# A change to a kernel

A Trainium2 kernel in Tile for eight cores. Each change is traced through the code before it is run; then its result is given, and at the end why.

## The inputs

From the reference program:

~~~python
D_MODEL = 1024
BATCH = 1
SEQ = 512
DEPTH = 2
MEM_LEN = 256
D_POOL = D_MODEL // 2
POOL_WINDOWS = (2, 4, 8, 16)
N_POOL_GROUPS = len(POOL_WINDOWS)
POOL_GROUP_DIM = D_POOL // N_POOL_GROUPS
D_SG = D_MODEL // 2
N_SG_HEADS = 4
SG_HEAD_DIM = D_SG // N_SG_HEADS
CHUNK = 128
D_CONV = D_MODEL
CONV_WIDTH = 3
N_XHEADS = 4
XHEAD_DIM = D_MODEL // N_XHEADS
N_GROUPS = 4
EXPERTS_PER_GROUP = 8
N_EXPERTS = N_GROUPS * EXPERTS_PER_GROUP
TOP_K_INNER = 2
D_EXPERT = 512
DISPATCH_BLOCK = 128
N_EVEN = (DEPTH + 1) // 2
N_ODD = DEPTH // 2
ALPHA = (2.0 * DEPTH) ** 0.25
BETA = (8.0 * DEPTH) ** -0.25
LN_EPS = 1e-5
kernel_name = "hybrid_pool_sgate_shortconv_hmoe_deepnorm"
_drawn_inputs = setup_float32
def setup_float32(seed: int = 0) -> dict:
    key = jax.random.key(0)
    ks = iter(jax.random.split(key, 40))
    f32 = jnp.float32
    D = D_MODEL
    def nrm(shape, scale):
        return jax.random.normal(next(ks), shape, f32) * scale
    d_in_even = D_POOL + 2 * D_SG
    return {
        "x": nrm((BATCH, SEQ, D), 1.0),
        "mem": nrm((BATCH, MEM_LEN, D), 1.0),
        "w_in_even": nrm((N_EVEN, D, d_in_even), D ** -0.5),
        "w_pool": nrm((N_EVEN, N_POOL_GROUPS, POOL_GROUP_DIM, POOL_GROUP_DIM), POOL_GROUP_DIM ** -0.5),
        "pool_scale": 1.0 + nrm((N_EVEN, D_POOL), 0.1),
        "ln_v_g": 1.0 + nrm((N_EVEN, D_SG), 0.02),
        "ln_v_b": nrm((N_EVEN, D_SG), 0.02),
        "w_spatial": nrm((N_EVEN, N_SG_HEADS, CHUNK, CHUNK), CHUNK ** -0.5),
        "b_spatial": 1.0 + nrm((N_EVEN, N_SG_HEADS, CHUNK), 0.1),
        "w_out_even": nrm((N_EVEN, D_POOL + D_SG, D), (D_POOL + D_SG) ** -0.5 * BETA),
        "w_in_odd": nrm((N_ODD, D, 3 * D_CONV), D ** -0.5),
        "conv_w": nrm((N_ODD, D_CONV, CONV_WIDTH), CONV_WIDTH ** -0.5),
        "conv_b": nrm((N_ODD, D_CONV), 0.02),
        "w_out_odd": nrm((N_ODD, D_CONV, D), D_CONV ** -0.5 * BETA),
        "wq_x": nrm((DEPTH, D, D), D ** -0.5),
        "wk_x": nrm((DEPTH, D, D), D ** -0.5),
        "wv_x": nrm((DEPTH, D, D), D ** -0.5 * BETA),
        "wo_x": nrm((DEPTH, D, D), D ** -0.5 * BETA),
        "ln_g": 1.0 + nrm((DEPTH, 3, D), 0.02),
        "ln_b": nrm((DEPTH, 3, D), 0.02),
        "wr_group": nrm((DEPTH, D, N_GROUPS), D ** -0.5),
        "br_group": nrm((DEPTH, N_GROUPS), 0.01),
        "wr_expert": nrm((DEPTH, N_GROUPS, D, EXPERTS_PER_GROUP), D ** -0.5),
        "br_expert": nrm((DEPTH, N_GROUPS, EXPERTS_PER_GROUP), 0.01),
        "w1": nrm((DEPTH, N_EXPERTS, D, D_EXPERT), D ** -0.5),
        "w3": nrm((DEPTH, N_EXPERTS, D, D_EXPERT), D ** -0.5),
        "w2": nrm((DEPTH, N_EXPERTS, D_EXPERT, D), D_EXPERT ** -0.5 * BETA),
    }
def setup_float32(seed=0):
    import zlib
    import numpy as np
    out = dict(_drawn_inputs(seed))
    spreads = {}
    factors = {'ln_v_g': 24.374,
     'ln_v_b': 22.972,
     'conv_b': 5.206,
     'br_group': 47.615,
     'br_expert': 7.54,
     'b_spatial': 3.417}
    for name, (base, spread) in spreads.items():
        noise = np.random.default_rng([zlib.crc32(name.encode()), seed]).standard_normal(out[name].shape)
        drawn = base * np.exp(spread * noise) if base else spread * noise
        out[name] = __import__('jax').numpy.asarray(drawn.astype(out[name].dtype))
    for name, factor in factors.items():
        out[name] = (out[name] * factor).astype(out[name].dtype)
    return out
def setup_inputs():
    return {k: jnp.asarray(v).astype(jnp.bfloat16) for k, v in setup_float32(0).items()}
~~~

## The kernel

This version passes the check below. Parts that the changes do not touch are left out, as marked.

~~~python
# ... lines 1 to 3 stand in the diff
BF = mybir.dt.bfloat16
F32 = mybir.dt.float32
AF = mybir.ActivationFunctionType
ALU = mybir.AluOpType
AX = mybir.AxisListType
GROUP = [list(range(8))]
ALPHA = float((2.0 * 2) ** 0.25)
EPS = 1e-5
CAP = 96
LIMIT = CAP
NSLOT = 4 * CAP
WIN = (2, 4, 8, 16)
RING = 10
def input_shard_spec():
    a = ("core_a", "core_b", "hbm")
    return {
        "w1": (None, a, None, None),
        "w3": (None, a, None, None),
        "w2": (None, a, None, None),
        "wk_x": (None, None, a),
        "wv_x": (None, None, a),
        "wr_group": (None, a, None),
# ... lines 26 to 56 stand in the diff
        run(tc, ins, outs, env, cnt, flag, False)
        most = nc.values_load(flag[0:1, 0:1], min_val=0, max_val=512)
        with tc.If(most > LIMIT):
            run(tc, ins, outs, env, cnt, flag, True)
# ... lines 61 to 67 stand in the diff
            tc.sbuf_pool(name="ring" + sfx, bufs=RING) as rpool, \
            tc.sbuf_pool(name="act" + sfx, bufs=1) as apool, \
            tc.sbuf_pool(name="act2" + sfx, bufs=2) as bpool, \
            tc.psum_pool(name="ps" + sfx, bufs=7) as pspool, \
            tc.psum_pool(name="wps" + sfx, bufs=1) as wpsum:
        def ps(name):
            return pspool.tile([128, 512], F32, tag="ps", name=name)
        def psb(name):
            return pspool.tile([128, 1024], BF, tag="ps", name=name)
        plan = []
        def add(key, src):
# ... lines 79 to 92 stand in the diff
                two("woo", ins["w_out_odd"][0])
            two(f"wq{l}", ins["wq_x"][l])
            two(f"wo{l}", ins["wo_x"][l])
            for e in range(5):
                if e < 4:
                    add(f"w1{l}{e}", ins["w1"][l, e].rearrange("(k p) f -> p k f", p=128))
                    add(f"w3{l}{e}", ins["w3"][l, e].rearrange("(k p) f -> p k f", p=128))
                if e > 0 and not dense:
                    add(f"w2{l}{e - 1}", ins["w2"][l, e - 1].rearrange("(k p) f -> p k f", p=128))
            for e in range(4 if dense else 0):
                add(f"w2{l}{e}", ins["w2"][l, e].rearrange("(k p) f -> p k f", p=128))
# ... lines 104 to 110 stand in the diff
        def load_next():
# ... lines 112 to 118 stand in the diff
                k = src.shape[1]
# ... lines 120 to 131 stand in the diff
                if hist:
                    after(d, hist[-1], False)
                if state["dep"] is not None:
                    after(d, state["dep"])
                    state["dep"] = None
                hist.append(d)
            wt[key] = v
        wkv1 = apool.tile([128, 2, 8, 128], BF, name="wkv1")
        late = {"odd": [(wkv1[:, j], ins[nm][1].rearrange("(p k) f -> p k f", k=8)) for j, nm in enumerate(("wk_x", "wv_x"))]}
        def pump():
            while state["nxt"] <= state["target"] and state["nxt"] < state["done"] + RING:
                load_next()
                for o_, i_ in late.get(order[state["nxt"] - 1], ()):
                    d = nc.sync.dma_start(out=o_, in_=i_)
                    after(d, hist[-3])
                    after(d, hist[-1], False)
                    hist.append(d)
        def permit(key, dep=None):
            state["target"] = order.index(key)
            state["dep"] = dep
            pump()
        order = [k for k, _ in plan]
        def done(key):
            assert order[state["done"]] == key, (order[state["done"]], key)
# ... lines 156 to 196 stand in the diff
        V.memset(onesd[:], 1.0 / 1024.0)
# ... lines 198 to 203 stand in the diff
        for l in range(2):
            G.dma_start(out=wrm[:, l, 4:36].rearrange("p (g e) -> p g e", g=4), in_=ins["wr_expert"][l].rearrange("g p e -> p g e"))
        G.dma_start(out=br[:, :, 0:4], in_=ins["br_group"].rearrange("(o l) g -> o l g", o=1))
        G.dma_start(out=br[:, :, 4:36], in_=ins["br_expert"].rearrange("(o l) g e -> o l (g e)", o=1))
        cwb = cpool.tile([128, 4], BF, name="cwb")
        G.dma_start(out=cwb[:, 0:3], in_=ins["conv_w"][0])
        G.dma_start(out=cwb[:, 3:4], in_=ins["conv_b"].rearrange("o p -> p o"))
        wr = cpool.tile([128, 8, 72], BF, name="wr")
        warmps = wpsum.tile([128, 512], F32, name="warmps")
        def warm(n, dep):
            sync = dep is not None and dep.ins.engine != mybir.EngineType.PE
            for i in range(n):
# ... lines 216 to 231 stand in the diff
            return vec[:, 48 + (l * 3 + i) * 8:48 + (l * 3 + i) * 8 + 8]
        def bc(ap, n):
            return ap.unsqueeze(2).to_broadcast([ap.shape[0], ap.shape[1], n])
        last = {}
        def h4(p):
            return p[:, 0:256].rearrange("p (k t) -> p k t", k=4)
        def mm_2(wfun, rhs, name):
            out = [ps(name) for _ in range(2)]
            for hf in range(2):
                mm_t(h4(out[hf]), lambda k, m: wfun(k, m + 4 * hf), rhs, 8, 4)
            return [h4(o) for o in out]
        def mm_t(out3, wfun, rhs, nk, nm):
            for m in range(nm):
                for k in range(nk):
                    last["mm"] = PE.matmul(out3[:, m, :], lhsT=wfun(k, m), rhs=rhs(k), start=(k == 0), stop=(k == nk - 1))
        def v8(p):
            return p[:, 0:512].rearrange("p (k t) -> p k t", k=8)
        def wsel(a, b):
            return lambda k, m: (wt[a] if m < 4 else wt[b])[:, k, (m % 4) * 128:(m % 4) * 128 + 128]
        lnd = {}
        def layer_norm(mix, x32, l, i):
            yb = apool.tile([128, 8, 64], BF, tag="lnyb", name="lnyb")
            y = apool.tile([128, 8, 64], F32, tag="lny", name="lny")
            sq = apool.tile([128, 8, 64], BF, tag="lnsq", name="lnsq")
            hs = (slice(0, 4), slice(4, 8))
            for j, h in enumerate(hs):
                dyb = V.scalar_tensor_tensor(out=yb[:, h], in0=x32[:, h], scalar=ALPHA, in1=mix[j], op0=ALU.mult, op1=ALU.add)
                S.activation(sq[:, h], yb[:, h], AF.Square)
            for j, h in enumerate(hs):
                after(V.scalar_tensor_tensor(out=y[:, h], in0=x32[:, h], scalar=ALPHA, in1=mix[j], op0=ALU.mult, op1=ALU.add), dyb, False)
            st, st2 = ps("lnst"), ps("lnst2")
# ... lines 263 to 266 left out
            warm(3, d)
            lnd["pe"] = d
            mu2 = bpool.tile([128, 64], F32, tag="lnm", name="lnm")
            S.activation(mu2[:], st[:, 0:64], AF.Square)
            var = bpool.tile([128, 64], F32, tag="lnv", name="lnvar")
            g, b = lng(l, i), lnb(l, i)
            d = V.tensor_tensor(out=y[:], in0=y[:], in1=st[:, 0:64].unsqueeze(1).to_broadcast([128, 8, 64]), op=ALU.subtract)
            V.scalar_tensor_tensor(out=var[:], in0=st2[:, 0:64], scalar=EPS, in1=mu2[:], op0=ALU.add, op1=ALU.subtract)
            S.activation(var[:], var[:], AF.Ln)
            S.activation(var[:], var[:], AF.Exp, scale=-0.5)
            warm(2, d)
            xo = bpool.tile([128, 8, 64], F32, tag="x32", name="x32")
            xb = bpool.tile([128, 8, 64], BF, tag="xb", name="xb")
            parts = ((V, slice(0, 5)), (G, slice(5, 8)))
            for E, h in parts:
                d = E.tensor_tensor(out=y[:, h], in0=y[:, h], in1=bc(g[:, h], 64), op=ALU.mult)
                if E is V:
                    warm(2, d)
            for E, h in parts:
                n = h.stop - h.start
                d = E.tensor_tensor(out=y[:, h], in0=y[:, h], in1=var[:].unsqueeze(1).to_broadcast([128, n, 64]), op=ALU.mult)
                if E is V:
                    warm(2, d)
            for E, h in reversed(parts):
# ... lines 291 to 355 stand in the diff
            p = ps("kps")
            for k in range(8):
                d = PE.matmul(p[:, 0:256], lhsT=w[:, 0, k, :], rhs=memT[:, k, :], start=(k == 0), stop=(k == 7))
                if dep is not None:
                    after(d, dep, False)
            for t in range(2):
                for k in range(8):
# ... lines 363 to 393 stand in the diff
        def attention(l, xb):
            pq = mm_2(wsel(f"wq{l}0", f"wq{l}1"), lambda k: xb[:, k, :], "pq")
            done(f"wq{l}0")
            done(f"wq{l}1")
            qT = apool.tile([128, 8, 64], BF, tag="qT", name="qT")
            pe = apool.tile([128, 2, 256], BF, tag="pe", name="pe")
            pT = apool.tile([128, 2, 2, 128], BF, tag="pT", name="pT")
            oT = apool.tile([128, 8, 64], BF, tag="oT", name="oT")
            for g in range(2):
                V.tensor_scalar(qT[:, 4 * g:4 * g + 4], pq[g], 1.0 / 16.0, None, ALU.mult)
            pss = [ps("psc") for _ in range(2)]
            for g in range(2):
                for hh in range(2):
                    h = 2 * g + hh
                    for j in range(2):
                        d = PE.matmul(pss[g][hh * 64:hh * 64 + 64, 0:256], lhsT=qT[:, 2 * h + j, :], rhs=kv[:, 2 * h + j, 0:256], start=(j == 0), stop=(j == 1))
            warm(2, d)
            px = [ps("px") for _ in range(2)]
            ex, mxs = [], []
            for g in range(2):
                mx = bpool.tile([128, 3], F32, tag="mx", name="mx")
                V.reduce_max(mx[:, 0:1], pss[g][:, 0:256], AX.X, negate=True)
                ex.append(S.activation(pe[:, g, :], pss[g][:, 0:256], AF.Exp, bias=mx[:, 0:1], accum_out=mx[:, 1:2]))
                mxs.append(mx)
            warm(2, ex[0])
            for g in range(2):
                mx = mxs[g]
                V.reciprocal(mx[:, 2:3], mx[:, 1:2])
                dr = bpool.tile([128, 128], BF, tag="dr", name="dr")
                V.tensor_scalar(dr[:], ident[:], mx[:, 2:3], None, ALU.mult)
                pt = ps("pt")
# ... lines 425 to 427 left out
                if g == 0:
                    S.activation(pT[:, g], ptv, AF.Copy)
                else:
                    V.tensor_copy(out=pT[:, g], in_=ptv)
            for g in range(2):
                po = ps("po")
                for hh in range(2):
                    h = 2 * g + hh
                    for j in range(2):
                        for t in range(2):
                            d = PE.matmul(h4(po)[:, 2 * hh + j, :], lhsT=kv[:, 2 * h + j, 256 + t * 128:384 + t * 128], rhs=pT[:, g, t, hh * 64:hh * 64 + 64], start=(t == 0), stop=(t == 1))
                            after(d, dpt, False)
                if g == 0:
                    S.activation(oT[:, 0:4], h4(po), AF.Copy)
# ... lines 442 to 444 left out
            for g in range(2):
                for hf in range(2):
                    for k in range(4 * g, 4 * g + 4):
                        for m in range(4):
                            PE.matmul(h4(px[hf])[:, m, :], lhsT=wf(k, m + 4 * hf), rhs=oT[:, k, :], start=(k == 0 and m == 0), stop=(k == 7), skip_group_check=True)
            done(f"wo{l}0")
            done(f"wo{l}1")
            return [h4(p) for p in px]
        def share_router():
            with tc.collective(replica_groups=GROUP, shared_outs=[wr[:]], sems=1) as cc:
                inc = cc.remote_dma_broadcast_einops(wr[:], wrm[:].rearrange("p l e -> p (l e)"), remote_sem=cc.sems[0], repeat="R p f -> S p R f")
                cc.wait_inc(cc.sems[0], inc, acquire=[wr[:]])
        def moe(l, xb):
            ptx = [psb("ptx") for _ in range(2)]
            for pc_ in range(2):
                for k in range(2 * pc_, 2 * pc_ + 2):
                    for h in range(2):
                        dtr = PE.transpose(ptx[pc_][h * 64:h * 64 + 64, (k % 2) * 128:(k % 2) * 128 + 128], xb[:, h * 4 + k, :], ident[:])
            xtok = apool.tile([128, 512], BF, tag="xtok", name="xtok")
            for pc_ in range(2):
                S.activation(xtok[:, pc_ * 256:pc_ * 256 + 256], ptx[pc_][:, 0:256], AF.Copy)
            pr = ps("pr")
            for h in range(2):
                after(PE.matmul(pr[h * 64:h * 64 + 64, 0:36], lhsT=ones[0:1, 0:64], rhs=br[:, l, :], start=True, stop=False), lnd["pe"], False)
            for k in range(8):
                for h in range(2):
                    dpr = PE.matmul(pr[h * 64:h * 64 + 64, 0:36], lhsT=xb[:, k, :], rhs=wr[:, k, l * 36:l * 36 + 36], start=False, stop=(k == 7))
                    after(dpr, dtr, False)
            warm(4, dpr)
            gm = bpool.tile([128, 4], F32, tag="gm", name="gm")
# ... lines 475 to 500 left out
            xall = apool.tile([128, 2, 8, 256], BF, tag="xall", name="xall")
            gall = apool.tile([128, 8, 32], F32, tag="gall", name="gall")
            mall = apool.tile([128, 8, 32], BF, tag="mall", name="mall")
            with tc.collective(replica_groups=GROUP, shared_outs=[xall[:], gall[:], mall[:]], sems=4) as cc:
                i0 = cc.remote_dma_broadcast_einops(xall[:, 0], xtok[:, 0:256], remote_sem=cc.sems[0], repeat="R p f -> S p R f")
                i3 = cc.remote_dma_broadcast_einops(mall[:], sel[:], remote_sem=cc.sems[3], repeat="R p f -> S p R f")
                i2 = cc.remote_dma_broadcast_einops(xall[:, 1], xtok[:, 256:512], remote_sem=cc.sems[2], repeat="R p f -> S p R f")
                i1 = cc.remote_dma_broadcast_einops(gall[:], gt[:], remote_sem=cc.sems[1], repeat="R p f -> S p R f")
                cc.wait_inc(cc.sems[3], i3, acquire=[mall[:]])
                cc.wait_inc(cc.sems[0], i0, acquire=[xall[:, 0]])
                cc.wait_inc(cc.sems[2], i2, acquire=[xall[:, 1]])
                cc.wait_inc(cc.sems[1], i1, acquire=[gall[:]])
# ... lines 513 to 567 left out
                py = [ps("py") for _ in range(2)]
# ... lines 569 to 623 left out
        def moe_dense(l, xb, gt):
            xTd = apool.tile([128, 8, 512], BF, tag="xall", name="xTd")
            gall = apool.tile([128, 8, 32], F32, tag="gall", name="gall")
            with tc.collective(replica_groups=GROUP, shared_outs=[xTd[:], gall[:]], sems=2) as cc:
                i0 = cc.remote_dma_broadcast_einops(xTd[:], xb[:].rearrange("p k t -> p (k t)"), remote_sem=cc.sems[0], repeat="R p f -> S p R f")
                i1 = cc.remote_dma_broadcast_einops(gall[:], gt[:], remote_sem=cc.sems[1], repeat="R p f -> S p R f")
                cc.wait_inc(cc.sems[0], i0, acquire=[xTd[:]])
                cc.wait_inc(cc.sems[1], i1, acquire=[gall[:]])
# ... lines 632 to 636 left out
            for e in range(4):
# ... lines 638 to 643 left out
                for f in range(4):
# ... lines 645 to 652 left out
                    V.tensor_tensor(out=sl[:], in0=sl[:], in1=pw[1][:], op=ALU.mult)
                    V.tensor_tensor(out=hd[:, e * 4 + f, :], in0=sl[:], in1=gb[:], op=ALU.mult)
                done(f"w1{l}{e}")
                done(f"w3{l}{e}")
            def piece(q):
                bk = [ps("psct") for _ in range(2)]
                for dt in range(2):
                    d0 = (2 * q + dt) * 128
                    for j in range(16):
                        d = PE.matmul(bk[dt][:], lhsT=wt[f"w2{l}{j // 4}"][:, j % 4, d0:d0 + 128], rhs=hd[:, j, :], start=(j == 0), stop=(j == 15))
                return bk, d
            res = combine(l, piece, lambda out, in_: V.tensor_copy(out=out, in_=in_))
            for e in range(4):
                done(f"w2{l}{e}")
            return res
        def combine(l, piece, evac):
# ... lines 669 to 671 left out
            with tc.collective(replica_groups=GROUP, shared_outs=[rcv], sems=4) as cc:
                incs = []
                for q in range(4):
# ... lines 675 to 677 left out
                    incs.append(cc.remote_dma_broadcast_einops(rcv[:, q], stg[:, q].rearrange("p s k t -> p s (k t)"), remote_sem=cc.sems[q], rearrange="R p S f -> S p R f"))
                for q in range(4):
                    cc.wait_inc(cc.sems[q], incs[q], acquire=[rcv[:, q]])
            px = [ps("pff") for _ in range(2)]
            for q in range(4):
                for r in range(8):
                    d = PE.matmul(px[q // 2][:, (q % 2) * 128:(q % 2) * 128 + 128], lhsT=ident[:], rhs=rcv[:, q, r, :], start=(r == 0), stop=(r == 7))
                    if q == 0 and r == 0:
                        after(d, dps, False)
                if q == 1:
                    warm(4, d)
            if l == 0:
                permit("woo0", dst)
            return [h4(p) for p in px]
        x32, xb = layer_norm(mix, x32[:], 0, 0)
        share_router()
        x32, xb = layer_norm(attention(0, xb), x32[:], 0, 1)
        mo = moe(0, xb)
        x32, xb = layer_norm(mo, x32[:], 0, 2)
        xTall = apool.tile([128, 8, 512], BF, tag="xall", name="xTall")
        kvm1 = kv_part(wkv1, lnd["pe"])
        with tc.collective(replica_groups=GROUP, shared_outs=[xTall[:], kv[:]], sems=2) as cc:
            i0 = cc.remote_dma_broadcast_einops(xTall[:], xb[:].rearrange("p k t -> p (k t)"), remote_sem=cc.sems[0], repeat="R p f -> S p R f")
            i1 = cc.remote_dma_broadcast_einops(kv[:], kvm1[:], remote_sem=cc.sems[1], repeat="R p f -> S p R f")
            cc.wait_inc(cc.sems[0], i0, acquire=[xTall[:]])
            cc.wait_inc(cc.sems[1], i1, acquire=[kv[:]])
        xTr = xTall[:].rearrange("p r (k t) -> p k r t", k=8)
        diag = apool.tile([128, 3, 128], BF, name="diag")
        cwf = cpool.tile([128, 4], F32, name="cwf")
        after(V.tensor_copy(out=cwf[:], in_=cwb[:]), lnd["d"], False)
        for j in range(3):
            V.tensor_scalar(diag[:, j, :], ident[:], cwf[:, j:j + 1], None, ALU.mult)
        zcp = apool.tile([128, 514], BF, name="zcp")
        after(V.memset(zcp[:, 0:2], 0.0), lnd["d"], False)
        warm(5, lnd["d"])
        pin = [ps("pin") for _ in range(3)]
        def channel_mm(j, ks):
            for k in ks:
                d = PE.matmul(pin[j][:].rearrange("p (r t) -> p r t", r=8), lhsT=wt["odd"][:, j, k, :], rhs=xTr[:, k], start=(k == 0), stop=(k == 7))
                if j == 0 and k == 0:
                    permit("wq10", d)
            return d
        channel_mm(0, range(8))
        channel_mm(1, range(8))
        d = channel_mm(2, range(4))
        cgT = apool.tile([128, 512], F32, name="cgT")
        S.activation(cgT[:], pin[0][:], AF.Copy)
        V.tensor_tensor(out=zcp[:, 2:514], in0=cgT[:], in1=pin[1][:], op=ALU.mult)
        pcv = ps("pcv")
        for j in range(3):
            dcv = PE.matmul(pcv[:], lhsT=diag[:, j, :], rhs=zcp[:, j:j + 512], start=(j == 0), stop=(j == 2))
            after(dcv, d, False)
        for k in range(4, 8):
            d = PE.matmul(pin[2][:].rearrange("p (r t) -> p r t", r=8), lhsT=wt["odd"][:, 2, k, :], rhs=xTr[:, k], start=False, stop=(k == 7))
            after(d, dcv, False)
# ... lines 733 to 739 stand in the diff
        with tc.collective(replica_groups=GROUP, shared_outs=[gT[:]], sems=1) as cc:
            i0 = cc.remote_dma_broadcast_einops(gT[:], gS[:], remote_sem=cc.sems[0], rearrange="R p S f -> S p R f")
            cc.wait_inc(cc.sems[0], i0, acquire=[gT[:]])
        warm(6, dgS)
        mix = mm_2(wsel("woo0", "woo1"), lambda k: gT[:, k, :], "mix1")
        done("woo0")
        done("woo1")
        x32, xb = layer_norm(mix, x32[:], 1, 0)
        x32, xb = layer_norm(attention(1, xb), x32[:], 1, 1)
        x32, xb = layer_norm(moe(1, xb), x32[:], 1, 2)
        otok = apool.tile([128, 1024], BF, tag="xw", name="otok")[0:64]
        for j in range(2):
            pt = psb("otok")
            for k in range(4):
                PE.transpose(pt[0:64, k * 128:(k + 1) * 128], xb[:, 4 * j + k, :], ident[:])
            if j == 0:
                V.tensor_copy(out=otok[:, 0:512], in_=pt[0:64, 0:512])
            else:
                S.activation(otok[:, 512:1024], pt[0:64, 0:512], AF.Copy)
        oall = apool.tile([128, 2, 8, 512], BF, tag="x16", name="oall")[0:64]
        with tc.collective(replica_groups=GROUP, shared_outs=[oall], sems=2) as cc:
            i0 = [cc.remote_dma_broadcast_einops(oall[:, j], otok[:, j * 512:(j + 1) * 512], remote_sem=cc.sems[j], repeat="R p f -> S p R f") for j in range(2)]
            for j in range(2):
                cc.wait_inc(cc.sems[j], i0[j], acquire=[oall[:, j]])
        for j in range(2):
            nc.sync.dma_start(out=outs[0][0][:, j * 512:(j + 1) * 512].rearrange("(r p) d -> p r d", p=64), in_=oall[:, j])
~~~

## The check

Each version is built for the chip and then run in the instruction-level simulator with its race detector on. The run must end, and the outputs must be finite and agree with the reference within bounds. A version can fail by a data race, a semaphore race, a deadlock, NaN or inf, wrong values, a read of memory that it has not written, or a refusal by the build. The simulator fills memory that was never written with NaN and refuses most reads of bytes that still belong to an earlier tile. Tile gives a tile its slot at its first write; tiles of one tag take their slots in the order in which the code first writes them, while other ready work may be reordered; a deadlock over slots is found when the kernel is built.

## Change 1, to the kernel above

~~~diff
--- before.py
+++ after.py
@@ -1,3 +1,4 @@
+import ml_dtypes
 import numpy as np
 import concourse.bass as bass
 from concourse import mybir
@@ -26,31 +27,28 @@
         "wr_expert": (None, None, a, None),
         "conv_w": (None, a, None),
         "conv_b": (None, a),
+        "pool_scale": (None, a),
+        "ln_v_g": (None, a),
+        "ln_v_b": (None, a),
     }
 def core_table():
-    t = np.zeros((8, 128, 386), np.float32)
+    t = np.zeros((8, 128, 4, 128), np.float32)
+    i = np.arange(128)[:, None]
+    o = np.arange(128)[None, :]
     for c in range(8):
-        t[c, :, 0] = 1.0
-        if c == 0:
-            t[c, :64, 0] = 0.0
-        for g, w in enumerate(WIN):
-            pos = 64 * c + np.arange(64) + 1
-            t[c, :, 1 + 64 * g:1 + 64 * (g + 1)] = (1.0 / np.minimum(pos, w))[None, :]
-        i = np.arange(64)[:, None]
-        jw = np.arange(128)[None, :]
-        if c % 2:
-            m = jw <= 64 + i
-        else:
-            m = (jw >= 64) & (jw - 64 <= i)
-        t[c, :64, 257:385] = m
-        t[c, :, 385] = float(c > 0)
-    return t
+        w = WIN[c // 2]
+        inside = ((i <= o) & (i > o - w)).astype(np.float32)
+        first = inside / np.minimum(o + 1, w) - (i == o)
+        t[c, :, 0] = first.astype(ml_dtypes.bfloat16)
+        t[c, :, 1] = first - t[c, :, 0]
+        t[c, :, 2] = inside / w - (i == o)
+        t[c, :, 3] = (i - 128 > o - w) / w
+    return t.astype(ml_dtypes.bfloat16)
 def kernel(tc, ins, outs):
     nc = tc.nc
     env = dict(
         sp=nc.sync.partition_id(), dve=nc.vector.partition_id(), act=nc.scalar.partition_id(),
-        dtab=nc.inline_tensor(core_table(), name="core_table"),
-        dident=nc.inline_tensor(np.eye(128, dtype=np.float32), name="ident_f"))
+        dtab=nc.inline_tensor(core_table(), name="core_table"))
     with tc.sbuf_pool(name="flag", bufs=1) as fpool:
         cnt = fpool.tile([1, 4], F32, name="cnt")
         flag = fpool.tile([1, 1], mybir.dt.int32, name="flag")
@@ -61,7 +59,7 @@
 def run(tc, ins, outs, env, cnt, flag, dense):
     nc = tc.nc
     pid_sp, pid_dve, pid_act = env["sp"], env["dve"], env["act"]
-    dtab, dident = env["dtab"], env["dident"]
+    dtab = env["dtab"]
     sfx = "_d" if dense else ""
     V, S, G, PE = nc.vector, nc.scalar, nc.gpsimd, nc.tensor
     with tc.sbuf_pool(name="const" + sfx, bufs=1) as cpool, \
@@ -79,14 +77,11 @@
             plan.append((key, src))
         def kslab(ap, c0, c1):
             return ap[:, c0:c1].rearrange("(k p) f -> p k f", p=128)
-        we = ins["w_in_even"][0]
-        add("wea", kslab(we, 0, 512))
-        add("weu", kslab(we, 512, 1024))
-        add("wev", kslab(we, 1024, 1536))
         def two(key, ap):
             add(key + "0", kslab(ap, 0, 512))
             add(key + "1", kslab(ap, 512, 1024))
-        two("woe", ins["w_out_even"][0])
+        for j in range(2):
+            add(f"woe{j}", [ins["w_out_even"][0][h * 512:h * 512 + 512, j * 512:j * 512 + 512].rearrange("(k p) f -> p k f", p=64) for h in range(2)])
         for l in range(2):
             if l == 1:
                 add("odd", [ins["w_in_odd"][0][:, bass.ds(pid_sp * 128 + c0, 128)].rearrange("(k p) f -> p k f", p=128) for c0 in (1024, 2048, 0)])
@@ -104,7 +99,6 @@
         wt = {}
         state = dict(nxt=0, done=0, target=-1, dep=None)
         hist = []
-        mids = {}
         def after(inst, dep, sync=True):
             cls = mybir.DependencyClass.Sync if sync else mybir.DependencyClass.NoSync
             tc.add_manual_dep(inst.ins, dep.ins.name, mybir.DependencyInfo(cls, mybir.DependencyReason.DATA), reason="paced")
@@ -112,7 +106,10 @@
             key, src = plan[state["nxt"]]
             state["nxt"] += 1
             t = rpool.tile([128, 4096], BF, tag="w", name="w_" + key)
-            if isinstance(src, list):
+            if isinstance(src, list) and len(src) == 2:
+                v = t[:].rearrange("p (k f) -> p k f", k=8)
+                pieces = [(v[0:64], src[0]), (v[64:128], src[1])]
+            elif isinstance(src, list):
                 v = t[:, 0:1024 * len(src)].rearrange("p (j k f) -> p j k f", j=len(src), k=8)
                 pieces = [(v[:, j], sj) for j, sj in enumerate(src)]
             else:
@@ -120,12 +117,7 @@
                 v = t[:].rearrange("p (k f) -> p k f", k=k)
                 hk = k // 2
                 pieces = [(v[:, :hk], src[:, :hk]), (v[:, hk:], src[:, hk:])]
-            for pi, (o_, i_) in enumerate(pieces):
-                if pi == 1 and key in mids:
-                    for dd in mids[key]():
-                        after(dd, hist[-1], False)
-                        hist.append(dd)
-                    del hist[-3:]
+            for o_, i_ in pieces:
                 d = nc.sync.dma_start(out=o_, in_=i_)
                 if len(hist) >= 3:
                     after(d, hist[-3])
@@ -156,41 +148,37 @@
             state["done"] += 1
             pump()
         ident = cpool.tile([128, 128], BF, name="ident")
-        tab = cpool.tile([128, 386], F32, name="tab")
-        xw = apool.tile([128, 1024], BF, tag="xw", name="xw")
-        xr = ins["x"][0]
-        own = pid_sp * 64
-        pm = (pid_sp + 7) % 8 * 64
-        par_sp = (pid_act % 2) * 64
-        mids["wea"] = lambda: (
-            nc.sync.dma_start(out=xw[64:128, :], in_=xr[bass.ds(own, 64), :]),
-            nc.sync.dma_start(out=xw[0:64, :], in_=xr[bass.ds(pm, 64), :]),
-            nc.sync.dma_start(out=tab[:], in_=dtab[bass.ds(pid_sp, 1)].squeeze(0)))
-        permit("weu")
-        wsp = cpool.tile([64, 4, 128], BF, name="wsp")
-        wsr = ins["w_spatial"][0]
-        bsp = cpool.tile([1, 4, 64], BF, name="bsp")
-        wpool = cpool.tile([128, 4, 128], BF, name="wpool")
-        lnv = cpool.tile([1, 2, 512], BF, name="lnv")
-        vecr = cpool.tile([100, 128], BF, name="vecr")
+        G.memset(ident[:], 1.0)
+        G.affine_select(ident[:], ident[:], [[1, 128]], ALU.is_equal, 0.0, base=0, channel_multiplier=-1)
+        xo = apool.tile([128, 1024], BF, tag="xw", name="xo")[0:64]
+        wev = apool.tile([128, 8, 64], BF, name="wev")
+        weu = apool.tile([128, 8, 64], BF, name="weu")
+        wea = apool.tile([128, 8, 128], BF, name="wea")
+        tab = cpool.tile([128, 4, 128], BF, name="tab")
+        we = ins["w_in_even"][0]
+        sp_loads = (
+            (xo, ins["x"][0][bass.ds(pid_sp * 64, 64), :]),
+            (wev[:], we[:, bass.ds(pid_sp * 64 + 1024, 64)].rearrange("(k p) f -> p k f", p=128)),
+            (weu[:], we[:, bass.ds(pid_sp * 64 + 512, 64)].rearrange("(k p) f -> p k f", p=128)),
+            (wea[:], we[:, bass.ds(pid_sp // 2 * 128, 128)].rearrange("(k p) f -> p k f", p=128)),
+            (tab[:], dtab[bass.ds(pid_sp, 1)].squeeze(0)))
+        for o_, i_ in sp_loads:
+            hist.append(nc.sync.dma_start(out=o_, in_=i_))
+        wsp = cpool.tile([128, 128], BF, name="wsp")
+        bsp = cpool.tile([1, 128], BF, name="bsp")
+        wpool = cpool.tile([128, 64], BF, name="wpool")
+        lnv = cpool.tile([1, 2, 64], BF, name="lnv")
+        psc = cpool.tile([64, 1], BF, name="psc")
+        vecr = cpool.tile([96, 128], BF, name="vecr")
         memt = apool.tile([128, 2, 1024], BF, tag="PT", name="memt")
         wkv = apool.tile([128, 2, 8, 128], BF, tag="ys", name="wkv")
-        G.dma_start(out=ident[:], in_=dident[:])
-        G.dma_start(out=wpool[:], in_=ins["w_pool"][0].rearrange("g c d -> c g d"))
-        G.dma_start(out=vecr[96:100, :], in_=ins["pool_scale"].rearrange("o (k p) -> (o k) p", p=128))
-        G.dma_start(out=vecr[0:48, :], in_=ins["ln_g"].rearrange("l i (k p) -> (l i k) p", p=128))
-        G.dma_start(out=vecr[48:96, :], in_=ins["ln_b"].rearrange("l i (k p) -> (l i k) p", p=128))
-        G.dma_start(out=lnv[:, 0, :], in_=ins["ln_v_g"][0:1, :])
-        G.dma_start(out=lnv[:, 1, :], in_=ins["ln_v_b"][0:1, :])
-        S.dma_start(out=wsp[:, :, 64:128], in_=wsr[:, bass.ds(par_sp, 64), bass.ds(par_sp, 64)].rearrange("h i j -> i h j"))
-        S.dma_start(out=wsp[:, :, 0:64], in_=wsr[:, bass.ds(par_sp, 64), 0:64].rearrange("h i j -> i h j"))
-        S.dma_start(out=bsp[:], in_=ins["b_spatial"][0:1, :, bass.ds(par_sp, 64)])
-        hist.append(nc.sync.dma_start(out=memt[:], in_=ins["mem"][0].rearrange("(t p) d -> p t d", p=128)))
-        after(hist[-1], hist[-4])
-        for j, nm in enumerate(("wk_x", "wv_x")):
-            hist.append(nc.sync.dma_start(out=wkv[:, j], in_=ins[nm][0].rearrange("(p k) f -> p k f", k=8)))
-            after(hist[-1], hist[-4])
-        permit("w300")
+        head = pid_act // 2
+        S.dma_start(out=wsp[:], in_=ins["w_spatial"][0][bass.ds(head, 1)].squeeze(0))
+        S.dma_start(out=lnv[:, 0, :], in_=ins["ln_v_g"][0:1, :])
+        S.dma_start(out=lnv[:, 1, :], in_=ins["ln_v_b"][0:1, :])
+        S.dma_start(out=bsp[:], in_=ins["b_spatial"][0][bass.ds(head, 1), :])
+        S.dma_start(out=wpool[:], in_=ins["w_pool"][0][bass.ds(head, 1), :, bass.ds(pid_act % 2 * 64, 64)].squeeze(0))
+        S.dma_start(out=psc[:], in_=ins["pool_scale"].rearrange("o p -> p o"))
         ones = cpool.tile([128, 512], BF, name="ones")
         V.memset(ones[:], 1.0)
         onesd = cpool.tile([128, 128], BF, name="onesd")
@@ -198,6 +186,27 @@
         id2 = cpool.tile([128, 64], BF, name="id2")
         V.tensor_copy(out=id2[0:64, :], in_=ident[0:64, 0:64])
         V.tensor_copy(out=id2[64:128, :], in_=ident[64:128, 64:128])
+        p = psb("xps")
+        for k in range(8):
+            dxt = PE.transpose(p[:, k * 64:(k + 1) * 64], xo[:, k * 128:(k + 1) * 128], ident[0:64, 0:64])
+        xoT = apool.tile([128, 8, 64], BF, name="xoT")
+        dxo = V.tensor_copy(out=xoT[:], in_=p[:, 0:512].rearrange("p (k t) -> p k t", k=8))
+        xTe = apool.tile([128, 8, 512], BF, tag="xall", name="xTe")
+        with tc.collective(replica_groups=GROUP, shared_outs=[xTe[:]], sems=1) as cc:
+            i0 = cc.remote_dma_broadcast_einops(xTe[:], xoT[:].rearrange("p k t -> p (k t)"), remote_sem=cc.sems[0], repeat="R p f -> S p R f")
+            cc.wait_inc(cc.sems[0], i0, acquire=[xTe[:]])
+        G.dma_start(out=vecr[0:48, :], in_=ins["ln_g"].rearrange("l i (k p) -> (l i k) p", p=128))
+        G.dma_start(out=vecr[48:96, :], in_=ins["ln_b"].rearrange("l i (k p) -> (l i k) p", p=128))
+        G.affine_select(wsp[:], wsp[:], [[-1, 128]], ALU.is_ge, 0.0, base=0, channel_multiplier=1)
+        x32 = bpool.tile([128, 8, 64], F32, tag="x32", name="x32")
+        G.tensor_copy(out=x32[:], in_=xoT[:])
+        hist.append(nc.sync.dma_start(out=memt[:], in_=ins["mem"][0].rearrange("(t p) d -> p t d", p=128)))
+        after(hist[-1], hist[-4])
+        after(hist[-1], dxo)
+        for j, nm in enumerate(("wk_x", "wv_x")):
+            hist.append(nc.sync.dma_start(out=wkv[:, j], in_=ins[nm][0].rearrange("(p k) f -> p k f", k=8)))
+            after(hist[-1], hist[-4])
+        permit("w300")
         wrm = cpool.tile([128, 2, 36], BF, name="wrm")
         br = cpool.tile([1, 2, 36], BF, name="br")
         G.dma_start(out=wrm[:, :, 0:4], in_=ins["wr_group"].rearrange("l p g -> p l g"))
@@ -216,16 +225,14 @@
                 m = PE.matmul(warmps[:], lhsT=ones[:, 0:128], rhs=ones[:], start=True, stop=True)
                 if dep is not None:
                     after(m, dep, sync)
-        warm(8, None)
+        warm(8, dxt)
         iota1 = cpool.tile([128, CAP], BF, name="iota1")
         G.iota(iota1[:], [[1, CAP]], base=1, channel_multiplier=0, allow_small_or_imprecise_dtypes=True)
         upper = cpool.tile([64, 2, 64], BF, name="upper")
         V.memset(upper[:], 1.0)
         G.affine_select(upper[:], upper[:], [[0, 2], [1, 64]], ALU.is_gt, 0.0, base=0, channel_multiplier=-1)
         vps = psb("vps")
-        PE.transpose(vps[:, 0:100], vecr[:], ident[0:100, 0:100])
-        vec = cpool.tile([128, 100], F32, name="vec")
-        V.tensor_copy(out=vec[:], in_=vps[:, 0:100])
+        vec = cpool.tile([128, 96], F32, name="vec")
         def lng(l, i):
             return vec[:, (l * 3 + i) * 8:(l * 3 + i) * 8 + 8]
         def lnb(l, i):
@@ -291,65 +298,63 @@
                 lnd["d"] = E.tensor_tensor(out=xb[:, h], in0=y[:, h], in1=bc(b[:, h], 64), op=ALU.add)
             G.tensor_tensor(out=xo[:], in0=y[:], in1=bc(b, 64), op=ALU.add)
             return xo, xb
-        V.tensor_scalar(xw[:], xw[:], tab[:, 0:1], None, ALU.mult)
-        xwT = apool.tile([128, 8, 128], BF, name="xwT")
-        p = psb("xps")
+        xev = xTe[:].rearrange("p r (k t) -> p k r t", k=8)
+        pv = ps("pv")
+        for n in range(4):
+            for k in range(8):
+                PE.matmul(pv[:, n * 64:(n + 1) * 64], lhsT=xev[:, k, 2 * n:2 * n + 2], rhs=wev[:, k, :], start=(k == 0), stop=(k == 7))
+        vg = apool.tile([128, 4, 64], F32, tag="pe", name="vg")
+        S.activation(vg[:], pv[:, 0:256].rearrange("p (n f) -> p n f", n=4), AF.Gelu_apprx_tanh)
+        pu = ps("pu")
         for k in range(8):
-            PE.transpose(p[:, k * 128:(k + 1) * 128], xw[:, k * 128:(k + 1) * 128], ident[:])
-        V.tensor_copy(out=xwT[:], in_=p[:].rearrange("p (k t) -> p k t", k=8))
-        x32 = bpool.tile([128, 8, 64], F32, tag="x32", name="x32")
-        G.tensor_copy(out=x32[:], in_=xwT[:, :, 64:128])
-        wsm = apool.tile([64, 4, 128], BF, name="wsm")
-        V.tensor_tensor(out=wsm[:], in0=wsp[:], in1=tab[0:64, 257:385].unsqueeze(1).to_broadcast([64, 4, 128]), op=ALU.mult)
-        wsT = apool.tile([128, 4, 64], BF, name="wsT")
+            PE.matmul(pu[64:128, :].rearrange("p (r t) -> p r t", r=8), lhsT=weu[:, k, :], rhs=xev[:, k], start=(k == 0), stop=(k == 7))
+        uT = apool.tile([128, 512], F32, tag="lny", name="uT")
+        d = S.activation(uT[64:128], pu[64:128, :], AF.Gelu_apprx_tanh)
+        after(S.preload_act_table_set("natural_log_exp_and_others"), d)
+        bst = apool.tile([128, 4, 6], F32, name="bst")
+        ms = apool.tile([128, 4, 2], F32, name="ms")
+        for n in range(4):
+            V.bn_stats(bst[:, n, :], vg[:, n, :])
+        for n in range(4):
+            V.bn_aggr(ms[:, n, :], bst[:, n, :])
+        m2 = apool.tile([128, 4], F32, name="m2")
+        V.tensor_tensor(out=m2[:], in0=ms[:, :, 0], in1=ms[:, :, 0], op=ALU.mult)
+        V.tensor_tensor(out=ms[:, :, 1], in0=ms[:, :, 1], in1=m2[:], op=ALU.add)
+        msa = apool.tile([128, 8, 8], F32, name="msa")
+        with tc.collective(replica_groups=GROUP, shared_outs=[msa[:]], sems=1) as cc:
+            i0 = cc.remote_dma_broadcast_einops(msa[:], ms[:].rearrange("p n s -> p (n s)"), remote_sem=cc.sems[0], repeat="R p f -> S p R f")
+            cc.wait_inc(cc.sems[0], i0, acquire=[msa[:]])
+        pa = ps("pa")
+        for n in range(4):
+            for k in range(8):
+                dpv = PE.matmul(pa[:, n * 128:(n + 1) * 128], lhsT=xev[:, k, 2 * n:2 * n + 2], rhs=wea[:, k, :], start=(k == 0), stop=(k == 7))
+        aB = apool.tile([128, 4, 128], BF, name="aB")
+        V.tensor_copy(out=aB[:], in_=pa[:].rearrange("p (n f) -> p n f", n=4))
         p = psb("wsps")
-        for h in range(4):
-            PE.transpose(p[:, h * 64:(h + 1) * 64], wsm[:, h, :], ident[0:64, 0:64])
-        V.tensor_copy(out=wsT[:], in_=p[:, 0:256].rearrange("p (h i) -> p h i", h=4))
-        catT = apool.tile([128, 8, 64], BF, name="catT")
-        pa = ps("pa")
-        mm_t(pa[:, 0:320].rearrange("p (g t) -> p g t", g=4), lambda k, m: wt["wea"][:, k, m * 128:(m + 1) * 128], lambda k: xwT[:, k, 48:128], 8, 4)
-        done("wea")
-        pav = pa[:, 0:320].rearrange("p (g t) -> p g t", g=4)
-        aT = apool.tile([128, 4, 80], F32, name="aT")
-        V.tensor_copy(out=aT[:], in_=pav)
-        s1 = apool.tile([128, 4, 80], F32, name="s1")
-        V.tensor_tensor(out=s1[:, :, 1:80], in0=aT[:, :, 1:80], in1=aT[:, :, 0:79], op=ALU.add)
-        s2 = apool.tile([128, 3, 80], F32, name="s2")
-        V.tensor_tensor(out=s2[:, :, 3:80], in0=s1[:, 1:4, 3:80], in1=s1[:, 1:4, 1:78], op=ALU.add)
-        s3 = apool.tile([128, 2, 80], F32, name="s3")
-        V.tensor_tensor(out=s3[:, :, 7:80], in0=s2[:, 1:3, 7:80], in1=s2[:, 1:3, 3:76], op=ALU.add)
-        s4 = apool.tile([128, 1, 80], F32, name="s4")
-        V.tensor_tensor(out=s4[:, :, 15:80], in0=s3[:, 1:2, 15:80], in1=s3[:, 1:2, 7:72], op=ALU.add)
-        dT = apool.tile([128, 4, 64], F32, name="dT")
-        rc = tab[:, 1:257].rearrange("p (g t) -> p g t", g=4)
-        for g, s in enumerate((s1[:, 0], s2[:, 0], s3[:, 0], s4[:, 0])):
-            V.tensor_tensor(out=dT[:, g, :], in0=s[:, 16:80], in1=rc[:, g, :], op=ALU.mult)
-        dTb = apool.tile([128, 4, 64], BF, name="dTb")
-        V.tensor_tensor(out=dTb[:], in0=dT[:], in1=aT[:, :, 16:80], op=ALU.subtract)
-        pu = ps("pu")
-        mm_t(pu[:, 0:256].rearrange("p (g t) -> p g t", g=4), lambda k, m: wt["weu"][:, k, m * 128:(m + 1) * 128], lambda k: xwT[:, k, 64:128], 8, 4)
-        done("weu")
-        uT = apool.tile([128, 4, 64], F32, name="uT")
-        S.activation(uT[:], pu[:, 0:256].rearrange("p (g t) -> p g t", g=4), AF.Gelu_apprx_tanh)
-        pp = ps("pp")
-        for g in range(4):
-            dpp = PE.matmul(pp[:, g * 64:(g + 1) * 64], lhsT=wpool[:, g, :], rhs=dTb[:, g, :], start=True, stop=True)
-            after(dpp, last["mm"], False)
-        V.tensor_tensor(out=catT[:, 0:4, :], in0=pp[:, 0:256].rearrange("p (g t) -> p g t", g=4), in1=bc(vec[:, 96:100], 64), op=ALU.mult)
-        lnp = [ps("lnp") for _ in range(2)]
-        for j in range(2):
-            PE.matmul(lnp[j][:], lhsT=ones[0:1, 0:128], rhs=lnv[:, j, :], start=True, stop=True)
-        pv = ps("pv")
-        for k in range(8):
-            dpv = PE.matmul(pv[:], lhsT=xwT[:, k, :], rhs=wt["wev"][:, k, :], start=(k == 0), stop=(k == 7))
-        done("wev")
+        PE.transpose(p[:, 0:128], wsp[:], ident[:])
+        wsT = apool.tile([128, 128], BF, name="wsT")
+        V.tensor_copy(out=wsT[:], in_=p[:, 0:128])
+        lnp = ps("lnp")
+        PE.matmul(lnp[:, 0:128], lhsT=ones[0:1, 0:128], rhs=lnv[:].rearrange("o j f -> o (j f)"), start=True, stop=True)
         memT = apool.tile([128, 8, 256], BF, name="memT")
         for t in range(2):
             p = psb("mps")
             for k in range(8):
                 PE.transpose(p[:, k * 128:(k + 1) * 128], memt[:, t].rearrange("p (c k) -> p k c", k=8)[:, k], ident[:])
             S.activation(memT[:, :, t * 128:(t + 1) * 128], p[:].rearrange("p (k t) -> p k t", k=8), AF.Copy)
+        pd = ps("pd")
+        for n in range(4):
+            terms = [(n, 2), (n - 1, 3)] if n else [(0, 0), (0, 1)]
+            for j, (src, b) in enumerate(terms):
+                PE.matmul(pd[:, n * 128:(n + 1) * 128], lhsT=aB[:, src, :], rhs=tab[:, b, :], start=(j == 0), stop=(j == 1))
+        dTb = apool.tile([128, 512], BF, name="dTb")
+        S.activation(dTb[:], pd[:], AF.Copy)
+        pp = ps("pp")
+        dpp = PE.matmul(pp[0:64, :], lhsT=wpool[:], rhs=dTb[:], start=True, stop=True)
+        cS = apool.tile([128, 8, 64], BF, tag="gS", name="cS")
+        pscf = apool.tile([64, 1], F32, name="pscf")
+        V.tensor_copy(out=pscf[:], in_=psc[:])
+        V.tensor_scalar(cS[0:64].rearrange("p r t -> p (r t)"), pp[0:64, :], pscf[:], None, ALU.mult)
         kv = apool.tile([128, 8, 512], BF, name="kv")
         def kv_part(w, dep=None):
             kvm = bpool.tile([128, 512], BF, tag="kvm", name="kvm")
@@ -363,31 +368,33 @@
                     PE.matmul(p[:, 256 + t * 128:384 + t * 128], lhsT=memT[:, k, t * 128:(t + 1) * 128], rhs=w[:, 1, k, :], start=(k == 0), stop=(k == 7))
             S.activation(kvm[:], p[:], AF.Copy)
             return kvm
-        def kv_send(kvm):
-            with tc.collective(replica_groups=GROUP, shared_outs=[kv[:]], sems=1) as cc:
-                inc = cc.remote_dma_broadcast_einops(kv[:], kvm[:], remote_sem=cc.sems[0], repeat="R p f -> S p R f")
-                cc.wait_inc(cc.sems[0], inc, acquire=[kv[:]])
-        kv_send(kv_part(wkv, dpv))
-        vg = apool.tile([128, 512], F32, tag="pe", name="vg")
-        d = S.activation(vg[:], pv[:], AF.Gelu_apprx_tanh)
-        after(S.preload_act_table_set("natural_log_exp_and_others"), d)
-        bst = apool.tile([128, 6], F32, name="bst")
-        warm(4, V.bn_stats(bst[:], vg[:]))
-        bag = apool.tile([128, 2], F32, name="bag")
-        V.bn_aggr(bag[:], bst[:])
-        vr = apool.tile([128, 1], F32, name="vr")
-        V.tensor_scalar(vr[:], bag[:, 1:2], EPS, None, ALU.add)
+        st8 = apool.tile([128, 4, 2], F32, name="st8")
+        V.tensor_reduce(st8[:].rearrange("p n s -> p (n s)"), msa[:].rearrange("p r f -> p f r"), AX.X, ALU.add)
+        V.tensor_scalar(st8[:], st8[:], 0.125, None, ALU.mult)
+        V.tensor_tensor(out=m2[:], in0=st8[:, :, 0], in1=st8[:, :, 0], op=ALU.mult)
+        vr = apool.tile([128, 4], F32, name="vr")
+        V.scalar_tensor_tensor(out=vr[:], in0=st8[:, :, 1], scalar=EPS, in1=m2[:], op0=ALU.add, op1=ALU.subtract)
         S.activation(vr[:], vr[:], AF.Ln)
         S.activation(vr[:], vr[:], AF.Exp, scale=-0.5)
-        warm(3, V.tensor_scalar(vg[:], vg[:], bag[:, 0:1], vr[:], ALU.subtract, ALU.mult))
-        warm(2, V.tensor_tensor(out=vg[:], in0=vg[:], in1=lnp[0][:], op=ALU.mult))
-        vb = apool.tile([128, 512], BF, name="vb")
-        V.tensor_tensor(out=vb[:], in0=vg[:], in1=lnp[1][:], op=ALU.add)
-        pg = ps("pg")
-        PE.matmul(pg[:, 0:256], lhsT=ones[0:1, 0:128], rhs=bsp[:].rearrange("o h t -> o (h t)"), start=True, stop=False, skip_group_check=True)
-        for h in range(4):
-            PE.matmul(pg[:, h * 64:(h + 1) * 64], lhsT=vb[:, h * 128:(h + 1) * 128], rhs=wsT[:, h, :], start=False, stop=True, skip_group_check=True)
-        V.tensor_tensor(out=catT[:, 4:8, :], in0=uT[:], in1=pg[:, 0:256].rearrange("p (g t) -> p g t", g=4), op=ALU.mult)
+        V.tensor_tensor(out=vg[:], in0=vg[:], in1=bc(st8[:, :, 0], 64), op=ALU.subtract)
+        V.tensor_tensor(out=vg[:], in0=vg[:], in1=lnp[:, 0:64].unsqueeze(1).to_broadcast([128, 4, 64]), op=ALU.mult)
+        vb = apool.tile([128, 4, 64], BF, name="vb")
+        for n in range(4):
+            V.scalar_tensor_tensor(out=vb[:, n, :], in0=vg[:, n, :], scalar=vr[:, n:n + 1], in1=lnp[:, 64:128], op0=ALU.mult, op1=ALU.add)
+        psv = ps("psv")
+        PE.matmul(psv[64:128, :].rearrange("p (n t) -> p n t", n=4), lhsT=ones[0:1, 0:64], rhs=bsp[:].unsqueeze(1).to_broadcast([1, 4, 128]), start=True, stop=False, skip_group_check=True)
+        for n in range(4):
+            PE.matmul(psv[64:128, n * 128:(n + 1) * 128], lhsT=vb[:, n, :], rhs=wsT[:], start=False, stop=True, skip_group_check=True)
+        V.tensor_tensor(out=cS[64:128].rearrange("p r t -> p (r t)"), in0=uT[64:128], in1=psv[64:128, :], op=ALU.mult)
+        kvm0 = kv_part(wkv, dpp)
+        catT = apool.tile([128, 8, 64], BF, name="catT")
+        with tc.collective(replica_groups=GROUP, shared_outs=[catT[:], kv[:]], sems=2) as cc:
+            i0 = cc.remote_dma_broadcast_einops(catT[:], cS[:], remote_sem=cc.sems[0], rearrange="R p S f -> S p R f")
+            i1 = cc.remote_dma_broadcast_einops(kv[:], kvm0[:], remote_sem=cc.sems[1], repeat="R p f -> S p R f")
+            cc.wait_inc(cc.sems[0], i0, acquire=[catT[:]])
+            cc.wait_inc(cc.sems[1], i1, acquire=[kv[:]])
+        PE.transpose(vps[:, 0:96], vecr[:], ident[0:96, 0:96])
+        V.tensor_copy(out=vec[:], in_=vps[:, 0:96])
         mix = mm_2(wsel("woe0", "woe1"), lambda k: catT[:, k, :], "mix")
         done("woe0")
         done("woe1")
@@ -733,7 +740,7 @@
         done("odd")
         cvT = apool.tile([128, 512], F32, tag="lny", name="cvT")
         S.activation(cvT[:], pcv[:], AF.Identity, bias=cwf[:, 3:4])
-        gS = apool.tile([128, 8, 64], BF, name="gS")
+        gS = apool.tile([128, 8, 64], BF, tag="gS", name="gS")
         dgS = V.tensor_tensor(out=gS[:], in0=cvT[:].rearrange("p (r t) -> p r t", r=8), in1=pin[2][:].rearrange("p (r t) -> p r t", r=8), op=ALU.mult)
         permit("w111" if not dense else "w310", dgS)
         gT = apool.tile([128, 8, 64], BF, name="gT")
~~~

### Trace

1. Hunks in order.
 - Import of `ml_dtypes`.
 - Shard spec: `pool_scale`, `ln_v_g`, `ln_v_b` become per-core [1,64]. `core_table` becomes (8,128,4,128) bf16; `dident` goes.
 - Plan: `wea/weu/wev` leave the ring; `woe0/1` become two-piece lists of 64 partitions.
 - `load_next`: `mids` goes, a two-element list branch comes.
 - Prologue: `ident` by GpSimd; `xo, wev, weu, wea, tab` by five sync DMAs; small loads on the scalar queue.
 - Own-token transpose `xps`, `xoT`, collective into `xTe` (tag `xall`), then `vecr`, the `wsp` mask, `x32`, `memt`, `wkv`.
 - `warm(8, dxt)`; `vps` is first written later; `vec` is 96 wide.
 - Even mixer by features: `pv, pu, pa, wsps, lnp, mps, pd, pp, psv` (tag `ps`), collectives `msa` and `catT`+`kv`.
 - `gS` gains tag `gS`, shared with `cS`.

2. Does the ring bookkeeping still agree? The order is woe0, woe1, wq00, wq01, wo00, wo01, w100, w300 (index 7). `permit("w300")` issues eight loads, below `done + RING` = 10. `done("woe0")`, `done("woe1")`, then `done(f"wq{l}0")` match the assert. No printed line still names `mids`, `wea` in `wt`, or `dident`. `len(src) == 2` catches only `woe`; `odd` has three pieces.

3. Load pacing: `hist` holds five entries before `memt`, so `hist[-4]` exists. `memt` also waits on `dxo`, which needs `xps`, which needs `xo`, the first sync DMA. Nothing upstream of `dxo` needs `memt` or a ring load, so there is no cycle.

4. `woe` layout against `catT`. `v[0:64]` slot k holds rows 64k+p, and `v[64:128]` rows 512+64k+p. The exchange `"R p S f -> S p R f"` puts core R's `cS[:, S]` in `catT[:, R]`. Rows 0..63 of `cS` are pool features 64R+p and rows 64..127 gate features 64R+p. Slot k equals R, so the contraction pairs the right rows.

5. Table for c=5: `w = WIN[2]` = 8. Channels are `pid_sp // 2 * 128` = 256..383, which is group 2. `wpool` takes head 2, columns 64..127, giving features 320..383 = 64·5 onward.
 For n=0, terms (0,0),(0,1) sum the bf16 head and residue of `inside / min(o+1,w) - I`. For n=2, terms (2,2) and (1,3): block 3 keeps i-128 > o-8, so o=0 takes i=121..127, plus i=0 from block 2, eight entries. For n=3 the sources are 3 and 2. The window and the subtraction match the removed `dT - aT`. `aB` rounds the input to bf16, where `aT` was fp32; that is an error near 2^-9, in a value rounded to bf16 by `dTb` anyway.

6. Token order: `xTe` is [p, r, (k t)]. `xev[:, k, 2n:2n+2]` is [128,2,64], tokens 128n..128n+127, so for n=3 it takes r=6,7. All steps stay inside the partition, as the Trainium skill's SBUF page requires of dimensions after dim 0. The stationary free count is 128, output [128,64] for `pv` and [128,128] for `pa`. Is a two-level stationary pattern legal? The skill's SBUF page gives operands a 4-D tensor layout; whether the builder adds a stricter test is not printed.

7. PSUM groups: `pv` runs four groups in one bank, each with `start=(k==0)`. The Trainium skill's PSUM page says a start clears bits, not data, over the bank and written quadrants. Each group finishes its eight matmuls before the next starts in code, and the removed `wea` matmuls' `mm_t` has that form. If the scheduler interleaved two groups partial sums would be lost, but these are writes to one tile on one queue, hence ordered. In `psv`, one bias matmul starts all of partitions 64..127 × 512 columns, then four matmuls with `start=False` add on columns n·128: all bits there are set.

8. `psv` bias operand: `bsp[:].unsqueeze(1).to_broadcast([1,4,128])` is a moving read with step 0; output [64,4,128]. K=1 and M=64 agree with `ones[0:1,0:64]`. `pu` and `psv` both land on partitions 64..127, as do `uT[64:128]` and `cS[64:128]`, so the product needs no partition move. `pp[0:64]`, `pscf` and `cS[0:64]` agree as well. `uT` rows 0..63 are never written; are they read? The only reader is `in0=uT[64:128]`.

9. Vector operands: `vg*lnp`, `vb` with `in1=lnp[:,64:128]`, and `uT*psv` each take one PSUM tensor input. The [128,1] scalar `vr` is in SBUF.

10. Statistics: `bn_aggr` gives mean and variance over 64 features. `ms[...,1]` becomes var+mean². Eight equal shares are summed over r by the "p r f -> p f r" view and scaled by 0.125; `vr` = E2+EPS−mean², then Ln and Exp(−0.5). E2 is at least mean² up to fp32 rounding; with gelu values the variance is a substantial fraction, so Ln sees a positive input. `vb` = (v−mean)·g·rstd+b.

11. Mask: `affine_select` on `wsp` with step −1 and multiplier 1 keeps p−j ≥ 0, j ≤ i, and the transpose then makes `wsT[j,i]`. `ident` keeps j−p = 0, else 0. Both are in place on GpSimd over each core's own partitions, so the skill's warning about other cores' partitions does not bite.

12. Slots of tag `ps`, first writes: xps, pv, pu, pa, wsps, lnp, mps, mps, pd, pp, psv, kps, vps, with seven banks. The eighth (second mps) waits for a release; `xps` is released by `dxo`, early. `lnp` is held until `vb`, which needs the `msa` collective, itself needing only `pv`. `psv` (11th) needs four releases: xps, pv, pu, pa all end without `psv`. `vps`, created early by `psb`, takes a slot only at its transpose and is freed by the copy to `vec`. No cycle.

13. SBUF tags of one buffer: `xTe` is 8·512·2 = 8192 B, like `xall`; its readers (`pv, pu, pa`) precede the moe write. `vg` is 1024 B, equal to `pe`; `uT` 2048 B, equal to `lny`, last read by the `cS` product before `layer_norm` writes `y`. `cS` and `gS` are each 1024 B, and `cS`'s last reader is the collective, well ahead of `gS`. `memt` and `wkv` keep their tags. Growth in `act` (wev, weu, wea, xoT, aB, about 6 KiB) is met by the removed xwT, wsm, aT, s1..s4 and dT, about 8.5 KiB.

14. Late writes: is `vec` read before its copy? `lng`/`lnb` are called in `layer_norm`, after `V.tensor_copy(out=vec[:]...)`. `vecr` rows 0..95 are all written by two DMAs before the transpose with `ident[0:96,0:96]`. `x32` now copies `xoT`, all 64 own tokens. `last["mm"]` has no remaining printed reader.

15. Collectives: three (`xTe`, `msa`, `catT`+`kv`) replace `kv_send`. Every increment has its `wait_inc` on its own semaphore, with `acquire` covering the whole destination: `catT` on sem 0, `kv` on sem 1. All eight cores run the same sequence.

16. Weighing: no fault followed from the steps. The riskiest new access is the remote write of `xTe` into the `xall` slot, and its reads are closed by `cc.wait_inc(cc.sems[0], i0, acquire=[xTe[:]])`. What remains open is builder taste: the [128,2,64] stationary pattern, the bf16 inline table and `is_equal` in `affine_select`; a smaller doubt is the bf16 `aB`. The forecast is that the version passes.

Verdict before the run: it passes the check (chance of passing: 77 in 100).

### Result

The version was refused by the build.

~~~text
AssertionError: matmul: the stationary operand (lhsT) lowers to [[4096, 128], [512, 2], [1, 64]], which must be a [K, M] pattern with exactly one free dimension (got 3 dims including the partition dim); slice or rearrange lhsT so its free dims merge (the compiler back end: "RHS AP can only have one free dimension")
~~~

## Trying a fix

The build refuses a stationary operand with two free dimensions. `xTe` holds 8·512 = 4096 elements per partition, laid out as core r, then k and token. The slice `xev[:, k, 2 * n:2 * n + 2]` therefore has 128 partitions of step 4096, two cores 512 apart and 64 tokens of step 1, which cannot merge. Change 1 brought it in with the `pv` matmuls, and the `pa` matmuls repeat it. Steps 6 and 16 left that pattern open. A repair can give each matmul one core's 64 tokens as `lhsT`. Writing even cores to PSUM partitions 0..63 and odd cores to 64..127 keeps every reader's layout and needs no copy. The moving `xev[:, k]` has the form `channel_mm` already uses.

~~~diff
--- before.py
+++ after.py
@@ -301,7 +301,8 @@
         xev = xTe[:].rearrange("p r (k t) -> p k r t", k=8)
         pv = ps("pv")
-        for n in range(4):
+        for r in range(8):
+            n, h = r // 2, r % 2 * 64
             for k in range(8):
-                PE.matmul(pv[:, n * 64:(n + 1) * 64], lhsT=xev[:, k, 2 * n:2 * n + 2], rhs=wev[:, k, :], start=(k == 0), stop=(k == 7))
+                PE.matmul(pv[h:h + 64, n * 64:(n + 1) * 64], lhsT=xev[:, k, r], rhs=wev[:, k, :], start=(k == 0), stop=(k == 7))
         vg = apool.tile([128, 4, 64], F32, tag="pe", name="vg")
         S.activation(vg[:], pv[:, 0:256].rearrange("p (n f) -> p n f", n=4), AF.Gelu_apprx_tanh)
@@ -326,7 +327,8 @@
             cc.wait_inc(cc.sems[0], i0, acquire=[msa[:]])
         pa = ps("pa")
-        for n in range(4):
+        for r in range(8):
+            n, h = r // 2, r % 2 * 64
             for k in range(8):
-                dpv = PE.matmul(pa[:, n * 128:(n + 1) * 128], lhsT=xev[:, k, 2 * n:2 * n + 2], rhs=wea[:, k, :], start=(k == 0), stop=(k == 7))
+                dpv = PE.matmul(pa[h:h + 64, n * 128:(n + 1) * 128], lhsT=xev[:, k, r], rhs=wea[:, k, :], start=(k == 0), stop=(k == 7))
         aB = apool.tile([128, 4, 128], BF, name="aB")
         V.tensor_copy(out=aB[:], in_=pa[:].rearrange("p (n f) -> p n f", n=4))
~~~

Each `lhsT` becomes [128, 64] with one free dimension, and token 64r+t lands on partition 64·(r%2)+t of block r//2, as `vg` and `aB` expect. A start clears bits only in its own two quadrants, and each group ends before the next there, so sums survive. Two loops grow from 32 to 64 matmuls, with no new tile. The remaining risk is a later fault that the early refusal hid, in slots, the collectives or another access pattern. Chance of passing: 72 in 100.

The patched version passed the check.

The run confirms that one core's tokens per `lhsT` build, and that no later fault was hidden; the patched version was not run on a chip. The patch cures the fault in both loops, though no run tested either hunk alone. Each loop issues 64 matmuls with 64 stationary columns where it had 32 with 128. Nothing of change 1 is given up, no order is added, and no further printed place needs mending.

## Why change 1 failed

The deciding rule is the builder's, stated in its refusal: the stationary operand is a [K, M] pattern with exactly one free dimension. Two free dimensions like these, of 2 and 64 elements, count as one only where the outer step equals the inner count times the inner step. Before the change, `pv` used `xwT[:, k, :]` and the pool projection used slices of `wt["wea"]` as `lhsT`, each one run of consecutive elements, so the rule was met.

On a chip. The build refuses this version, so no program exists and nothing reaches a chip.

The trace in hindsight. Step 6 is where the trace fell short. It formed `xev[:, k, 2n:2n+2]` as [128,2,64], asked "Is a two-level stationary pattern legal?", and leaned on the SBUF page's 4-D operand layout, which concerns operands in general and does not show that `lhsT` may have two free dimensions. It left the builder's test open, and step 16 called the point "builder taste" while forecasting a pass.

The outer step and the inner count were never set side by side. The printed code before the change also offered a contrast: `rhs=xTr[:, k]` puts the same kind of two-level view on the moving side, with `wt["odd"][:, j, k, :]` stationary. That marked the new use as untried.

Step 6's token order holds: the patched version keeps tokens 128n..128n+127 in block n and passes with the readers of `pv` and `pa` unchanged.

To carry over. When a change makes a sliced or rearranged view the `lhsT` of a matmul, write out its steps and counts and check that the free dimensions merge into one; a two-level pattern that serves as `rhs` is refused there.
